# FFN weight and activation block sums: staging tiles in the scratch pool and the timetable of their producers

A Trainium2 kernel in Tile, reviewed for correctness before it was run.

## The reference

~~~python
import jax, jax.numpy as jnp
from jax import lax
import numpy as np
D_MODEL = 1024
BATCH = 1
SEQ = 512
DEPTH = 2
N_MIXERS = 2
EPS = 1e-6
LRU_WIDTH = 1280
LRU_BLOCKS = 10
LRU_BLOCK_W = LRU_WIDTH // LRU_BLOCKS
LRU_CONV = 4
LRU_C = 8.0
N_HEADS = 16
HEAD_DIM = 64
N_KV = 4
GROUP = N_HEADS // N_KV
N_BRANCH = 3
CMP_BLOCK = 32
CMP_STRIDE = 16
CMP_HIDDEN = 256
SEL_BLOCK = 64
N_SELECT = 8
WINDOW = 512
Q_BLOCK = 64
FORCED_BONUS = 1e4
NEG = -1e30
Q_COLS = N_HEADS * HEAD_DIM
KV_COLS = 2 * N_KV * HEAD_DIM
NSA_IN = Q_COLS + N_BRANCH * KV_COLS + N_BRANCH * N_HEADS
D_FF = 3072
FFN_CONV = 3
kernel_name = "hybrid_rglru_nsa_convffn"
def rmsnorm(x, g):
    xf = x.astype(jnp.float32)
    y = xf * lax.rsqrt(jnp.mean(xf * xf, axis=-1, keepdims=True) + EPS)
    return (y * g.astype(jnp.float32)).astype(x.dtype)
def causal_dwconv(x, w, b):
    K, C = w.shape
    y = lax.conv_general_dilated(x, w[:, None, :].astype(x.dtype), window_strides=(1,),
                                 padding=[(K - 1, 0)], dimension_numbers=('NWC', 'WIO', 'NWC'),
                                 feature_group_count=C)
    return y + b.astype(x.dtype)
def alibi_slopes():
    s = 2.0 ** (-8.0 * np.arange(1, N_HEADS + 1) / N_HEADS)
    return jnp.asarray(s, dtype=jnp.float32).reshape(N_KV, GROUP)
def masked_softmax(s, m):
    return jax.nn.softmax(jnp.where(m, s, NEG), axis=-1)
def rglru_mixer(x, w_in, conv_w, conv_b, gate_w, gate_b, a_param, w_out):
    B, S, _ = x.shape
    y_br, x_br = jnp.split(x @ w_in, 2, axis=-1)
    y_br = jax.nn.gelu(y_br)
    xc = causal_dwconv(x_br, conv_w, conv_b)
    xb = xc.reshape(B, S, LRU_BLOCKS, LRU_BLOCK_W)
    g = jnp.einsum('bsnc,gncd->gbsnd', xb, gate_w).reshape(2, B, S, LRU_WIDTH)
    g = jax.nn.sigmoid(g.astype(jnp.float32) + gate_b.astype(jnp.float32)[:, None, None, :])
    r_gate, i_gate = g[0], g[1]
    log_a = -LRU_C * r_gate * jax.nn.softplus(-a_param.astype(jnp.float32))
    a = jnp.exp(log_a)
    mult = jnp.sqrt(-jnp.expm1(2.0 * log_a))
    bterm = mult * i_gate * xc.astype(jnp.float32)
    def combine(left, right):
        a1, b1 = left
        a2, b2 = right
        return a1 * a2, a2 * b1 + b2
    _, h = lax.associative_scan(combine, (a, bterm), axis=1)
    return (h.astype(x.dtype) * y_br) @ w_out
def nsa_mixer(x, w_in, cmp_pos, cmp_w1, cmp_b1, cmp_w2, w_out):
    B, S, _ = x.shape
    dt = x.dtype
    f32 = jnp.float32
    proj = x @ w_in
    q = proj[..., :Q_COLS].reshape(B, S, N_KV, GROUP, HEAD_DIM).transpose(0, 2, 3, 1, 4)
    q = q * (HEAD_DIM ** -0.5)
    kv = proj[..., Q_COLS:Q_COLS + N_BRANCH * KV_COLS].reshape(B, S, N_BRANCH, 2, N_KV, HEAD_DIM)
    kv = kv.transpose(2, 3, 0, 4, 1, 5)
    gates = jax.nn.sigmoid(proj[..., Q_COLS + N_BRANCH * KV_COLS:].astype(f32))
    gates = gates.reshape(B, S, N_BRANCH, N_KV, GROUP).transpose(2, 0, 3, 4, 1)
    slopes = alibi_slopes()
    n_cmp = (S - CMP_BLOCK) // CMP_STRIDE + 1
    cmp_start = jnp.arange(n_cmp) * CMP_STRIDE
    tok_idx = cmp_start[:, None] + jnp.arange(CMP_BLOCK)[None, :]
    def compress(t, pos, w1, b1, w2):
        blk = (t[:, :, tok_idx] + pos.astype(dt)).reshape(B, N_KV, n_cmp, CMP_BLOCK * HEAD_DIM)
        return jax.nn.gelu(blk @ w1 + b1.astype(dt)) @ w2
    k_cmp = compress(kv[0, 0], cmp_pos[0], cmp_w1[0], cmp_b1[0], cmp_w2[0])
    v_cmp = compress(kv[0, 1], cmp_pos[1], cmp_w1[1], cmp_b1[1], cmp_w2[1])
    cmp_end = cmp_start + CMP_BLOCK - 1
    cmp_center = cmp_start.astype(f32) + (CMP_BLOCK - 1) / 2.0
    n_sel = S // SEL_BLOCK
    n_top = min(N_SELECT, n_sel)
    sel_j = jnp.arange(n_sel)
    overlap = ((cmp_start[:, None] < (sel_j[None, :] + 1) * SEL_BLOCK) &
               (cmp_start[:, None] + CMP_BLOCK > sel_j[None, :] * SEL_BLOCK)).astype(f32)
    k_blocks = kv[1, 0].reshape(B, N_KV, n_sel, SEL_BLOCK, HEAD_DIM)
    v_blocks = kv[1, 1].reshape(B, N_KV, n_sel, SEL_BLOCK, HEAD_DIM)
    gather = jax.vmap(jax.vmap(lambda blk, ix: blk[ix]))
    pad = ((0, 0), (0, 0), (WINDOW, 0), (0, 0))
    k_win = jnp.pad(kv[2, 0], pad)
    v_win = jnp.pad(kv[2, 1], pad)
    def query_block(q0):
        qc = lax.dynamic_slice_in_dim(q, q0, Q_BLOCK, axis=3)
        gc = lax.dynamic_slice_in_dim(gates, q0, Q_BLOCK, axis=4)
        t = q0 + jnp.arange(Q_BLOCK)
        tf = t.astype(f32)
        sl = slopes[:, :, None, None]
        m_c = cmp_end[None, :] <= t[:, None]
        s = jnp.einsum('bgrqd,bgcd->bgrqc', qc, k_cmp, preferred_element_type=f32)
        s = s - sl * (tf[:, None] - cmp_center[None, :])
        p_cmp = masked_softmax(s, m_c) * m_c
        o_cmp = jnp.einsum('bgrqc,bgcd->bgrqd', p_cmp.astype(dt), v_cmp)
        imp = jnp.einsum('bgrqc,cj->bgqj', p_cmp, overlap)
        cur = t // SEL_BLOCK
        forced = (sel_j[None, :] == 0) | (sel_j[None, :] == cur[:, None]) | (sel_j[None, :] == cur[:, None] - 1)
        future = sel_j[None, :] > cur[:, None]
        score = jnp.where(forced, FORCED_BONUS, jnp.where(future, -1.0, imp))
        _, idx = lax.top_k(score, n_top)
        kg = gather(k_blocks, idx).reshape(B, N_KV, Q_BLOCK, n_top * SEL_BLOCK, HEAD_DIM)
        vg = gather(v_blocks, idx).reshape(B, N_KV, Q_BLOCK, n_top * SEL_BLOCK, HEAD_DIM)
        pos = (idx[..., None] * SEL_BLOCK + jnp.arange(SEL_BLOCK)).reshape(B, N_KV, Q_BLOCK, n_top * SEL_BLOCK)
        dist = (t[:, None] - pos)[:, :, None]
        s = jnp.einsum('bgrqd,bgqkd->bgrqk', qc, kg, preferred_element_type=f32)
        s = s - sl * dist.astype(f32)
        p = masked_softmax(s, dist >= 0)
        o_sel = jnp.einsum('bgrqk,bgqkd->bgrqd', p.astype(dt), vg)
        kw = lax.dynamic_slice_in_dim(k_win, q0, WINDOW + Q_BLOCK, axis=2)
        vw = lax.dynamic_slice_in_dim(v_win, q0, WINDOW + Q_BLOCK, axis=2)
        pos_w = q0 - WINDOW + jnp.arange(WINDOW + Q_BLOCK)
        dist_w = t[:, None] - pos_w[None, :]
        m_w = (dist_w >= 0) & (dist_w < WINDOW) & (pos_w[None, :] >= 0)
        s = jnp.einsum('bgrqd,bgkd->bgrqk', qc, kw, preferred_element_type=f32)
        s = s - sl * dist_w.astype(f32)
        p = masked_softmax(s, m_w)
        o_win = jnp.einsum('bgrqk,bgkd->bgrqd', p.astype(dt), vw)
        o = (gc[0][..., None] * o_cmp.astype(f32) + gc[1][..., None] * o_sel.astype(f32)
             + gc[2][..., None] * o_win.astype(f32)).astype(dt)
        return o.transpose(0, 3, 1, 2, 4).reshape(B, Q_BLOCK, Q_COLS)
    starts = jnp.arange(S // Q_BLOCK) * Q_BLOCK
    o = lax.map(query_block, starts)
    o = o.transpose(1, 0, 2, 3).reshape(B, S, Q_COLS)
    return o @ w_out
def conv_ffn(x, w_in, conv_w, conv_b, w_out):
    a, b = jnp.split(x @ w_in, 2, axis=-1)
    a = causal_dwconv(a, conv_w, conv_b)
    return (jax.nn.gelu(a) * b) @ w_out
def setup_inputs(seed: int = 0) -> dict:
    key = jax.random.key(seed)
    ks = iter(jax.random.split(key, 32))
    n_a = len(range(0, DEPTH, N_MIXERS))
    n_b = len(range(1, DEPTH, N_MIXERS))
    def nrm(shape, scale):
        return jax.random.normal(next(ks), shape, jnp.float32) * scale
    def gain(shape):
        return 1.0 + nrm(shape, 0.05)
    x = nrm((BATCH, SEQ, D_MODEL), 1.0)
    lru_norm_g = gain((n_a, D_MODEL))
    lru_w_in = nrm((n_a, D_MODEL, 2 * LRU_WIDTH), D_MODEL ** -0.5)
    lru_conv_w = nrm((n_a, LRU_CONV, LRU_WIDTH), LRU_CONV ** -0.5)
    lru_conv_b = nrm((n_a, LRU_WIDTH), 0.02)
    lru_gate_w = nrm((n_a, 2, LRU_BLOCKS, LRU_BLOCK_W, LRU_BLOCK_W), LRU_BLOCK_W ** -0.5)
    lru_gate_b = nrm((n_a, 2, LRU_WIDTH), 0.1)
    a_c = jax.random.uniform(next(ks), (n_a, LRU_WIDTH), jnp.float32, 0.9, 0.999)
    s = a_c ** (1.0 / LRU_C)
    lru_a_param = jnp.log(s) - jnp.log1p(-s)
    lru_w_out = nrm((n_a, LRU_WIDTH, D_MODEL), LRU_WIDTH ** -0.5)
    nsa_norm_g = gain((n_b, D_MODEL))
    nsa_w_in = nrm((n_b, D_MODEL, NSA_IN), D_MODEL ** -0.5)
    nsa_cmp_pos = nrm((n_b, 2, CMP_BLOCK, HEAD_DIM), 0.1)
    nsa_cmp_w1 = nrm((n_b, 2, CMP_BLOCK * HEAD_DIM, CMP_HIDDEN), (CMP_BLOCK * HEAD_DIM) ** -0.5)
    nsa_cmp_b1 = nrm((n_b, 2, CMP_HIDDEN), 0.02)
    nsa_cmp_w2 = nrm((n_b, 2, CMP_HIDDEN, HEAD_DIM), CMP_HIDDEN ** -0.5)
    nsa_w_out = nrm((n_b, Q_COLS, D_MODEL), Q_COLS ** -0.5)
    ffn_norm_g = gain((DEPTH, D_MODEL))
    ffn_w_in = nrm((DEPTH, D_MODEL, 2 * D_FF), D_MODEL ** -0.5)
    ffn_conv_w = nrm((DEPTH, FFN_CONV, D_FF), FFN_CONV ** -0.5)
    ffn_conv_b = nrm((DEPTH, D_FF), 0.02)
    ffn_w_out = nrm((DEPTH, D_FF, D_MODEL), D_FF ** -0.5)
    final_norm_g = gain((D_MODEL,))
    return {"x": x, "lru_norm_g": lru_norm_g, "lru_w_in": lru_w_in, "lru_conv_w": lru_conv_w,
            "lru_conv_b": lru_conv_b, "lru_gate_w": lru_gate_w, "lru_gate_b": lru_gate_b,
            "lru_a_param": lru_a_param, "lru_w_out": lru_w_out, "nsa_norm_g": nsa_norm_g,
            "nsa_w_in": nsa_w_in, "nsa_cmp_pos": nsa_cmp_pos, "nsa_cmp_w1": nsa_cmp_w1,
            "nsa_cmp_b1": nsa_cmp_b1, "nsa_cmp_w2": nsa_cmp_w2, "nsa_w_out": nsa_w_out,
            "ffn_norm_g": ffn_norm_g, "ffn_w_in": ffn_w_in, "ffn_conv_w": ffn_conv_w,
            "ffn_conv_b": ffn_conv_b, "ffn_w_out": ffn_w_out, "final_norm_g": final_norm_g}
def reference(x, lru_norm_g, lru_w_in, lru_conv_w, lru_conv_b, lru_gate_w, lru_gate_b,
              lru_a_param, lru_w_out, nsa_norm_g, nsa_w_in, nsa_cmp_pos, nsa_cmp_w1,
              nsa_cmp_b1, nsa_cmp_w2, nsa_w_out, ffn_norm_g, ffn_w_in, ffn_conv_w,
              ffn_conv_b, ffn_w_out, final_norm_g):
    h = x
    for layer in range(DEPTH):
        mixer, j = layer % N_MIXERS, layer // N_MIXERS
        if mixer == 0:
            h = h + rglru_mixer(rmsnorm(h, lru_norm_g[j]), lru_w_in[j], lru_conv_w[j], lru_conv_b[j],
                                lru_gate_w[j], lru_gate_b[j], lru_a_param[j], lru_w_out[j])
        else:
            h = h + nsa_mixer(rmsnorm(h, nsa_norm_g[j]), nsa_w_in[j], nsa_cmp_pos[j], nsa_cmp_w1[j],
                              nsa_cmp_b1[j], nsa_cmp_w2[j], nsa_w_out[j])
        h = h + conv_ffn(rmsnorm(h, ffn_norm_g[layer]), ffn_w_in[layer], ffn_conv_w[layer],
                         ffn_conv_b[layer], ffn_w_out[layer])
    return rmsnorm(h, final_norm_g)
_drawn_inputs = setup_inputs
def setup_inputs(seed=0):
    import zlib
    import numpy as np
    out = dict(_drawn_inputs(seed))
    spreads = {}
    factors = {'lru_gate_b': 3.014, 'nsa_norm_g': 2.73, 'nsa_cmp_b1': 8.0, 'ffn_conv_b': 3.863}
    for name, (base, spread) in spreads.items():
        noise = np.random.default_rng([zlib.crc32(name.encode()), seed]).standard_normal(out[name].shape)
        drawn = base * np.exp(spread * noise) if base else spread * noise
        out[name] = __import__('jax').numpy.asarray(drawn.astype(out[name].dtype))
    for name, factor in factors.items():
        out[name] = (out[name] * factor).astype(out[name].dtype)
    return out
~~~

## The kernel before

This version deadlocked:

~~~text
DeadlockException: Deadlock detected!
Tile wa_1976 (needed by I-1977, InstDMACopy from kernel.py::545) is waiting for a slot of tag 'wa' (without tag= or offset=, a tile's tag is its name) of pool 'ffn_w0' (bufs=2); all of that tag's slots are held by wa_1723, wa_1845.
Tile sg_1911 (needed by I-1912, InstTensorTensor from kernel.py::555) is waiting for a slot of tag 'sg' (without tag= or offset=, a tile's tag is its name) of pool 'ffn_s0' (bufs=1); all of that tag's slots are held by sg_1803.
If the tiles on a line above must be live at the same time, raise bufs= for their tag or give some of them another tag.
  line 1271, in kernel: with tile.TileContext(nc) as tc:
~~~

Parts that the change does not touch are left out, as marked.

~~~python
from contextlib import ExitStack
import numpy as np
import concourse.bass as bass
import concourse.bacc as bacc
import concourse.tile as tile
from concourse import mybir
from concourse.bass_utils import run_bass_kernel_spmd
F32 = mybir.dt.float32
F32R = mybir.dt.float32r
AF = mybir.ActivationFunctionType
ALU = mybir.AluOpType
AX = mybir.AxisListType
NEG = -1e30
NT = 512
KD = 8
NB = 10
NF = 24
DMA = 3
SSQ = (1, 1, 1, 1)
GB = 2
RX = 2
WARM = 10
WLO, QLO, KLO, OLO = True, 'G', 'V', 'V'
KG = 3
NP = 10
UNITS = ((3, (0,)), (3, (1,)), (0, (0, 1)), (2, (0,)), (2, (1,)), (1, (0,)), (1, (1,)))
WIN = (4.4, 5.2, 3.5, 3.51, 4.01, 3.51, 3.87)
LEAD = (5.41, 3.11)
BASE = 8.05
LAT_S = (0.94, 1.84, 2.46, 3.19, 2.0)
LAT_V = (0.8, 1.6, 2.5)
LAT_O = (0.73, 1.59, 3.03, 4.43)
CMP, CMP0 = 6.65, 4.26
CDIST = 9.5
GAP = 0.75
EVAC = 0.72
FILL = (
# ... lines 38 to 57 left out
HP = 100
KA, DEF = 8, 5
SLOPE = [2.0 ** (-0.5 * (h + 1)) for h in range(16)]
P_LRUG, P_NSAG, P_FFNG, P_FING = 0, 8, 16, 32
P_CW, P_CB, P_GB, P_AP = 40, 80, 90, 110
P_FW, P_FB = 120, 264
P_B1, P_POS = 312, 316
P_END = 380
C_ID, C_D, C_DC, C_SC, C_ROW, C_ONE, C_SL = 0, 128, 640, 768, 776, 777, 778
C_END = 794
# ... lines 68 to 85 left out
class Trunk:
    def __init__(self, ctx, tc, a, stages):
# ... lines 88 to 91 left out
        ep = lambda **k: ctx.enter_context(tc.tile_pool(**k))
# ... lines 93 to 96 left out
    def ring(self, *banks):
        banks = list(banks)
        def new():
            banks.append(banks.pop(0))
            return self.pp.tile([128, NT], F32, name=f"bank{banks[-1]}")
# ... lines 102 to 122 left out
    def wtile(self, i, dt, name):
        if i % 3 == RX and self.wx_in(i):
            return self.wx.tile([128, 1024], dt, name=name + "x")
        return self.wp.tile([128, 1024], dt, name=name)
# ... lines 127 to 141 left out
    def w(self):
# ... lines 143 to 149 left out
        while self.wsp < min(i + 1 + self.spl, len(self.ws)):
            with self.tc.high_priority(offset=HP):
                self._split(self.wsp)
            self.wsp += 1
        return self.wt.pop(i)
    def ahead(self):
        if self.wsp < len(self.ws):
# ... lines 157 to 166 left out
    def proj(self, ps, w, xs, ks, nk=KD, M=128, off=0):
        hi, lo = w
        for j, k in enumerate(ks):
            xh, xl = xs[k]
            sl = slice(j * M, (j + 1) * M)
            self.mm3(ps, hi[:, sl], lo[:, sl], xh, xl, k == 0, k == nk - 1)
    def tact(self, out, in_, func, **k):
# ... lines 174 to 180 left out
        for d in deps:
            self.tc.add_manual_dep(ins, d, mybir.DependencyInfo(
                mybir.DependencyClass.NoSync, mybir.DependencyReason.DATA), reason="table order")
        self.tins.append(ins.name)
    def norm_begin(self, gcol):
        self.gcol = gcol
        self.ssum = self.np_.tile([128, NT], F32, name="ssum", bufs=1)
# ... lines 188 to 192 left out
    def norm_split(self, k):
        x = self.x[k]
        g = self.prm[:, self.gcol + k:self.gcol + k + 1]
        xh = self.cp.tile([128, NT], F32R, name=f"xh{k}")
        xl = self.cp.tile([128, NT], F32R, name=f"xl{k}")
        self.S.activation(xh, x, AF.Copy, scale=g)
        self.V.scalar_tensor_tensor(xl, x, g, xh.bitcast(F32), op0=ALU.mult, op1=ALU.subtract)
        self.xs[k] = (xh, xl)
    def norm_sq(self, k, first):
# ... lines 202 to 204 left out
        else:
            sq = self.np_.tile([128, NT], F32, name="sq")
            self.S.activation(sq, x, AF.Square)
            self.sq_eng.tensor_add(self.ssum, self.ssum, sq)
    def norm_finish(self, newps):
        T, V = self.T, self.V
# ... lines 211 to 217 left out
        v = self.np_.tile([128, 4], F32, name="nv", bufs=1)
        V.tensor_scalar(v, ps[:, :4], 1.0 / 1024.0, 1e-6, op0=ALU.mult, op1=ALU.add)
        self.rtok = self.np_.tile([128, 4], F32, name="rtok", bufs=1)
        self.G.tensor_tensor(self.rtok, v, self.mhalf, op=ALU.pow)
    def norm_spread(self, newps):
        T = self.T
# ... lines 224 to 227 left out
        self.rbc = self.np_.tile([128, NT], F32, name="rbc", bufs=1)
        self.S.activation(self.rbc, ps, AF.Copy)
    def start(self):
        nc, a = self.nc, self.a
        self.prm = self.cp.tile([128, P_END], F32, name="prm")
        self.cst = self.cp.tile([128, C_END], F32, name="cst")
        self.x = [self.cp.tile([128, NT], F32, name=f"x{k}") for k in range(KD)]
        self.plan()
        self.tins, self.tgrp, self.manual = [], None, False
        self.mhalf = self.cp.tile([128, 4], F32, name="mhalf")
        self.V.memset(self.mhalf, -0.5)
        warm = self.cp.tile([128, 4], F32, name="warm")
        self.S.activation(warm, self.mhalf, AF.Copy)
        self._dma(0)
        src, n, _ = self.ws[0]
        h0, h1 = slice(0, n // 2), slice(n // 2, n)
        nc.scalar.dma_start(self.prm[:, :P_CW], a["prm"][:, :P_CW])
        nc.sync.dma_start(self.wraw[0][:, h0], src[:, h0])
        for k in range(KD):
            nc.sync.dma_start(self.x[k], a["x"][k])
            if k == 1:
                nc.sync.dma_start(self.wraw[0][:, h1], src[:, h1])
            if k == 4:
                self._dma(1)
# ... lines 252 to 255 left out
    def warm_up(self, n):
        z = self.np_.tile([128, NT], F32R, name="ssum", bufs=1)
# ... lines 258 to 261 left out
    def run(self):
        wx = ExitStack()
        extra = lambda: wx.enter_context(self.tc.tile_pool(name="wx", bufs=1))
# ... lines 265 to 272 left out
        self.ssum2 = self.np_.tile([128, NT], F32, name="rbc", bufs=1)
        for k in range(KD):
            self.norm_split(k)
            if k < KG:
                sq = self.ssum2 if k == 0 else self.np_.tile([128, NT], F32, name="sq")
# ... lines 278 to 298 left out
        if seq[-1][:3] != "ffn":
            for _ in self.final(slice(0, NT), self.ring(0, 1)):
                pass
    def resid(self, m, ps, last=True):
# ... lines 303 to 307 left out
    def final(self, ts, newps, sq=None):
        T, V, prm = self.T, self.V, self.prm
        n = (ts.stop - ts.start) // 128
        parts = [self.ssum[:, ts]] + ([sq] if sq is not None else [])
        ps = newps()
        for t in range(n):
# ... lines 314 to 316 left out
        v = self.np_.tile([128, 4], F32, name="fv")
        V.tensor_scalar(v[:, :n], ps[:, :n], 1.0 / 1024.0, 1e-6, op0=ALU.mult, op1=ALU.add)
        rt = self.np_.tile([128, 4], F32, name="frt")
# ... lines 320 to 325 left out
        for k in range(KD):
            x = self.x[k][:, ts]
            if "raw" not in self.stages:
                V.scalar_tensor_tensor(x, x, prm[:, P_FING + k:P_FING + k + 1], ps[:, :128 * n],
                                       op0=ALU.mult, op1=ALU.mult)
            (self.nc.scalar if k % 2 else self.nc.sync).dma_start(self.a["out"][k][:, ts], x)
    def lru(self):
        S, V, G, T, prm = self.S, self.V, self.G, self.T, self.prm
        with ExitStack() as s:
            hp = s.enter_context(self.tc.tile_pool(name="lru_h", bufs=1))
            p = s.enter_context(self.tc.tile_pool(name="lru_t", bufs=2))
# ... lines 337 to 344 left out
            def yev(n):
                y[n] = hp.tile([128, NT], F32R, name=f"hh{n}").bitcast(F32)
                V.tensor_mul(y[n], py[n], self.rbc)
            def conv(n):
                xr = p.tile([128, NT], F32, name="xr")
                V.tensor_mul(xr, px[n], self.rbc)
                xc[n] = p.tile([128, NT], F32, name="xc", bufs=3)
                S.activation(xc[n], xr, AF.Identity, scale=col(P_CW + 30 + n), bias=col(P_CB + n))
                for k in (2, 1, 0):
                    d = 3 - k
                    V.scalar_tensor_tensor(xc[n][:, d:], xr[:, :NT - d], col(P_CW + 10 * k + n),
                                           xc[n][:, d:], op0=ALU.mult, op1=ALU.add)
                ch = p.tile([128, NT], F32R, name="ch")
                cl = p.tile([128, NT], F32R, name="cl")
                S.activation(ch, xc[n], AF.Copy)
                V.tensor_sub(cl, xc[n], ch.bitcast(F32))
                xcs[n] = (ch, cl)
            gw = {}
            def gate_w(n):
                raw = p.tile([128, 256], F32, name="graw", bufs=GB)
                self.nc.sync.dma_start(raw, self.a["lru_gate"][n])
                hi = p.tile([128, 256], F32R, name="ghi", bufs=GB)
                lo = p.tile([128, 256], F32R, name="glo", bufs=GB)
                S.activation(hi, raw, AF.Copy)
                V.tensor_sub(lo, raw, hi.bitcast(F32))
                gw[n] = (hi, lo)
            def gate_mm(n):
# ... lines 372 to 375 left out
                for j in range(2):
                    ps = newg()
                    sl = slice(128 * j, 128 * j + 128)
                    self.mm3(ps, hi[:, sl], lo[:, sl], *xcs[n], True, True)
                    pg[n].append(ps)
            def gate_act(n):
                r[n] = hp.tile([128, NT], F32R, name=f"hl{n}").bitcast(F32)
                ig[n] = p.tile([128, NT], F32, name="ig", bufs=6)
                self.tact(r[n], pg[n][0], AF.Sigmoid, bias=col(P_GB + n))
                self.tact(ig[n], pg[n][1], AF.Sigmoid, bias=col(P_GB + 10 + n))
                u[n] = p.tile([128, NT], F32, name="u", bufs=6)
                self.tact(u[n], r[n], AF.Tanh, scale=self.sp[:, 0, n:n + 1])
                self.G.tensor_mul(ig[n], ig[n], xc[n])
            def exps(ns):
                for n in ns:
                    self.tact(r[n], r[n], AF.Exp, scale=self.sp[:, 1, n:n + 1])
            def sqrts(ns):
                for n in ns:
                    sq[n] = p.tile([128, NT], F32, name="sqr", bufs=5)
# ... lines 395 to 406 left out
            def back3(n):
                hh = hp.tile([128, NT], F32R, name=f"hh{n}")
                hl = hp.tile([128, NT], F32R, name=f"hl{n}")
                S.activation(hh, u[n], AF.Copy)
                V.tensor_sub(hl, u[n], hh.bitcast(F32))
                hy[n] = (hh, hl)
# ... lines 413 to 431 left out
            for n in range(NB):
# ... lines 433 to 444 left out
                if n == 0:
                    self.norm_finish(newacc)
                    project(py, 1)
                    self.norm_spread(newacc)
                    self.sp = self.softplus(hp)
                    gate_w(0)
                yev(n)
                tick()
            def outp(ps, w, ks, off=0):
                hi, lo = w
                for j, k in enumerate(ks):
                    sl = slice(off + j * 128, off + j * 128 + 128)
                    self.mm3(ps, hi[:, sl], lo[:, sl], *hy[k], k == 0, k == NB - 1)
            conv(NB - 1)
# ... lines 459 to 478 left out
    def softplus(self, hp):
        V, S = self.V, self.S
        t = lambda nm: hp.tile([128, NB], F32, name="sp_" + nm)
        z, nz, mx, ab, ex = t("z"), t("nz"), t("mx"), t("ab"), t("ex")
        V.tensor_scalar(z, self.prm[:, P_AP:P_AP + NB], -1.0, None, op0=ALU.mult)
        V.tensor_scalar(mx, z, 0.0, None, op0=ALU.max)
        V.scalar_tensor_tensor(ab, z, -1.0, z, op0=ALU.mult, op1=ALU.max)
        self.tact(ex, ab, AF.Exp, scale=-1.0)
        d, q, q2, po = t("d"), t("q"), t("q2"), t("po")
        V.tensor_scalar(d, ex, 2.0, None, op0=ALU.add)
        V.reciprocal(d, d)
        V.tensor_mul(q, ex, d)
        V.tensor_mul(q2, q, q)
        V.tensor_scalar(po, q2, 2.0 / 17.0, 2.0 / 15.0, op0=ALU.mult, op1=ALU.add)
        for k in (13, 11, 9, 7, 5, 3, 1):
            V.tensor_mul(po, po, q2)
            V.tensor_scalar(po, po, 2.0 / k, None, op0=ALU.add)
        V.tensor_mul(po, po, q)
        V.tensor_add(po, po, mx)
        sp = hp.tile([128, 2, NB], F32, name="sp")
        V.tensor_scalar(sp[:, 0], po, 4.0, None, op0=ALU.mult)
        V.tensor_scalar(sp[:, 1], po, -8.0, None, op0=ALU.mult)
        return sp
    def ffn_x(self, j, sp, hp):
        S, V = self.S, self.V
        g = lambda k: self.prm[:, self.gcol + k:self.gcol + k + 1]
        raw = sp.tile([128, 2048], F32, name="sg")
        r3 = raw.rearrange("p (s c) -> p s c", c=256)
        blk = lambda i: raw[:, 256 * i:256 * i + 256]
        xv = lambda k: self.x[k].rearrange("p (s c) -> p s c", c=256)
        S.activation(r3[:, 0:8:7], xv(2 * j), AF.Copy, scale=g(2 * j))
        S.activation(r3[:, 3:6:2], xv(2 * j + 1), AF.Copy, scale=g(2 * j + 1))
        b11, d1, d2, b21, t3, b22, t4, b12 = (blk(i) for i in range(8))
        V.tensor_sub(d1, b11, b12)
        V.scalar_tensor_tensor(d2, b22, -1.0, d1, op0=ALU.mult, op1=ALU.subtract)
        V.tensor_sub(t3, b22, b12)
        V.scalar_tensor_tensor(t4, d2, -1.0, b21, op0=ALU.mult, op1=ALU.subtract)
        his, los = [], []
        for n, (c0, c1) in enumerate(((0, 512), (512, 1024), (1024, 1792))):
            if n < 2:
                hi = self.cp.tile([128, NT], F32R, name=f"xh{2 * j + n}")
                lo = self.cp.tile([128, NT], F32R, name=f"xl{2 * j + n}")
            else:
                hi = hp.tile([128, 768], F32R, name=f"xth{j}")
                lo = hp.tile([128, 768], F32R, name=f"xtl{j}")
            S.activation(hi, raw[:, c0:c1], AF.Copy)
            V.tensor_sub(lo, raw[:, c0:c1], hi.bitcast(F32))
            for c in range(0, c1 - c0, 256):
                his.append(hi[:, c:c + 256])
                los.append(lo[:, c:c + 256])
        return his, los
    def ffn(self, l):
        S, V, G, T, prm, tc = self.S, self.V, self.G, self.T, self.prm, self.tc
        col = lambda c: prm[:, c:c + 1]
        with ExitStack() as s:
            pool = lambda n, b: s.enter_context(tc.tile_pool(name=f"{n}{l}", bufs=b, reuse_waits="tile"))
            hp = pool("ffn_h", 1)
            p = pool("ffn_t", 2)
            ep = pool("ffn_e", 1)
            xp = pool("ffn_x", 1)
            ip = pool("ffn_w", 2)
            sp = pool("ffn_s", 1)
            newR, newW, newO = self.ring(0, 1), self.ring(2, 3), self.ring(4, 5, 6, 7)
            raws, sums, wts = {}, {}, {}
            def w_dma(f):
                raws[f] = ip.tile([128, 2048], F32, name="wa")
                self.nc.sync.dma_start(raws[f], self.a["ffn_in"][l, f])
                wts[f] = {}
            A11, A12, A22, A21 = (slice(512 * i, 512 * i + 512) for i in range(4))
            def w_sum(f, n):
                w = raws[f]
                if n == 0:
                    sums[f] = sp.tile([128, 2048], F32, name="sg")
                t = sums[f]
                s1, s2, s3, s4 = (t[:, 512 * i:512 * i + 512] for i in range(4))
                if n == 0:
                    G.tensor_add(s1, w[:, A21], w[:, A22])
                elif n == 1:
                    V.tensor_add(s2, s1, w[:, A11])
                elif n == 2:
                    G.tensor_add(s3, w[:, A11], w[:, A21])
                else:
                    V.tensor_add(s4, s2, w[:, A12])
            SPLIT = {"a": (0, 0, 1024), "s": (1, 0, 1024), "t": (1, 1024, 2048), "d": (0, 1024, 1536)}
            def w_src(f, k):
                src, c0, c1 = SPLIT[k]
                return (sums if src else raws)[f][:, c0:c1], c1 - c0
            def w_hi(f, k):
                src, n = w_src(f, k)
                hi = (ep if k == "d" else sp).tile([128, n], F32R, name="wh" + k)
                S.activation(hi, src, AF.Copy)
                wts[f][k] = [hi]
            def w_lo(f, k):
                src, n = w_src(f, k)
                lo = (ep if k == "d" else sp).tile([128, n], F32R, name="wl" + k)
                V.tensor_sub(lo, src, wts[f][k][0].bitcast(F32))
                wts[f][k].append(lo)
            def o_split(e, end):
                i = self.wsp
                if i >= min(end, len(self.ws)):
                    return
                if e == "S":
                    hi = self.wtile(i, F32R, "whi")
                    S.activation(hi, self.wraw[i], AF.Copy)
                    self.wt[i] = (hi,)
                else:
                    lo = self.wtile(i, F32R, "wlo")
                    hi = self.wt[i][0]
# ... lines 587 to 595 left out
            for n in range(4):
                w_sum(0, n)
            for k in "astd":
                w_hi(0, k)
                w_lo(0, k)
            w_dma(1)
            X = [self.ffn_x(j, sp, ep if j == 3 else xp) for j in range(KD // 2)]
# ... lines 603 to 610 left out
            PROD = {"P1": ("a", 0, 0), "Q5": ("s", 0, 1), "Q6": ("s", 512, 2), "P2": ("a", 512, 3),
                    "P7": ("t", 0, 4), "P3": ("t", 512, 5), "Q4": ("d", 0, 6)}
            def product(f, name, out, first, js=range(4)):
                k, c, b = PROD[name]
                wh, wl = wts[f][k]
                for j in js:
                    sl = slice(c + 128 * j, c + 128 * j + 128)
                    xh, xl = X[j][0][b], X[j][1][b]
                    mm = lambda w, x, st: T.matmul(out, w, x, start=st, stop=True, skip_group_check=True)
# ... lines 620 to 622 left out
            def in_step(f, t0):
                st = {}
                lo, hi = slice(0, 256), slice(256, 512)
                R = lambda: st["R"][:, lo]
                W = lambda c: st["W"][:, c]
                def pe(t, name, where, first=False, js=range(4)):
                    def run():
# ... lines 630 to 633 left out
                        product(f, name, R() if where == "R" else W(where), first, js)
                    at(t0 + t, "T", run)
                if f == 0:
                    pe(-.3, "P1", "R", True, range(3))
# ... lines 638 to 645 left out
                pe(4.1, "P2", lo, False, range(3, 4) if f == 0 else range(4))
                pe(O1, "P7", "R")
                pe(O1 + 1.37, "P3", hi)
                pe(O1 + 2.74, "Q4", "R")
                def first():
                    st["a"] = p.tile([128, NT], F32, name="a")
                    S.activation(st["a"][:, lo], R(), AF.Copy)
                def q5():
                    st["c"] = p.tile([128, 256], F32, name="c")
                    S.activation(st["c"], W(hi), AF.Copy)
                at(t0 + 1.5, "S", first)
                at(t0 + 2.9, "S", q5)
                at(t0 + 4.3, "S", lambda: S.activation(st["a"][:, hi], R(), AF.Copy))
                e = t0 + O1 + 1.5
                at(e, "V", lambda: V.tensor_add(st["c"], R(), st["c"]))
                e += 1.4
# ... lines 662 to 664 left out
                def tap():
                    st["t"] = p.tile([128, NT], F32, name="t")
                    S.activation(st["t"], st["a"], AF.Identity, scale=col(c + 48), bias=col(P_FB + 24 * l + f))
                def conv(k):
                    d = 2 - k
# ... lines 670 to 675 left out
                at(e + 5.0, "G", lambda: G.tensor_mul(st["t"], st["t"], self.rbc))
                def out1(half):
                    ts = lo if half == 0 else hi
                    V.scalar_tensor_tensor(st["a"][:, ts], R() if half == 0 else st["c"], -1.0, st["t"][:, ts],
                                           op0=ALU.mult, op1=ALU.mult)
                at(e + 6.8, "V", lambda: out1(0))
                at(e + 7.2, "V", lambda: out1(1))
                def hhi():
                    hh = hp.tile([128, NT], F32R, name=f"fh{f % 8}")
                    S.activation(hh, st["a"], AF.Copy)
                    h[f] = [hh]
                def hlo():
                    hl = hp.tile([128, NT], F32R, name=f"fl{f % 8}")
                    V.tensor_sub(hl, st["a"], h[f][0].bitcast(F32))
                    h[f].append(hl)
                at(e + 7.7, "S", hhi)
                at(e + 8.5, "V", hlo)
                n = f + 1
                if n < NF:
                    if n + 1 < NF:
                        at(t0 + 1.6, "P", lambda: w_dma(n + 1))
                    at(t0 - 2.6, "G", lambda: w_sum(n, 0))
                    at(t0 - .9, "V", lambda: w_sum(n, 1))
                    at(t0 - .8, "G", lambda: w_sum(n, 2))
                    at(t0 + 1.0, "V", lambda: w_sum(n, 3))
                    for k, t in (("s", 4.6), ("a", 5.9), ("t", O1 + 2.9), ("d", O1 + 4.3)):
                        at(t0 + t, "S", lambda k=k: w_hi(n, k))
                        at(t0 + t + 1.1, "V", lambda k=k: w_lo(n, k))
            o, ow = {}, {}
            def o_mm(g, m, fs, ts=slice(0, NT)):
                hi, lo = ow[m // 2]
                for i in fs:
                    sl = slice(512 * (m % 2) + 128 * i, 512 * (m % 2) + 128 * i + 128)
                    hh, hl = h[4 * g + i]
                    self.mm3(o[m][:, :ts.stop - ts.start], hi[:, sl], lo[:, sl], hh[:, ts], hl[:, ts],
                             i == 0, i == 3)
            def o_step(g, m, t):
                def run():
                    if m % 2 == 0:
                        ow[m // 2] = self.wt.pop(self.wi)
                        self.wi += 1
                    o[m] = newO()
                    o_mm(g, m, range(4))
                at(t, "T", run)
                at(t + 2.95, "V", lambda: self.resid(m, o[m], last=False))
            wb, t0 = self.wi, 0.
            for f in range(NF):
                g = f // 4 - 1
                late = f % 4 == 0
                O1 = 5.5 + (2.75 if g >= 0 and not late else 0)
                in_step(f, t0)
                if g >= 0:
                    for e in range(2):
                        o_step(g, 2 * (f % 4) + e, t0 + (5.5 if e == 0 and not late else O1 + 4.1 + 2.75 * (e if late else 0)))
                    at(t0 + 5.6, "S", lambda f=f: o_split("S", wb + f - 2))
                    at(t0 + 6.8, "V", lambda f=f: o_split("V", wb + f - 2))
                t0 += 9.6 + (5.5 if g >= 0 else 0)
            at(4.0, "P", o_load)
            at(3.0, "T", lambda: self.norm_finish(newO))
# ... lines 735 to 754 left out
            if self.last:
                m = KD - 1
                fin = iter(())
                for hf in range(2):
                    ts = slice(256 * hf, 256 * hf + 256)
                    o[m] = newO()
                    o_mm(g, m, range(2), ts)
                    next(fin, None)
                    o_mm(g, m, range(2, 4), ts)
                    V.tensor_add(self.x[m][:, ts], o[m][:, :256], self.x[m][:, ts])
                    sq = self.np_.tile([128, NT], F32, name="sq")
                    S.activation(sq[:, :256], self.x[m][:, ts], AF.Square)
                    fin = self.final(ts, newO, sq[:, :256])
                for _ in fin:
                    pass
    def nsa_plan(self):
# ... lines 771 to 777 left out
        w += [(a["nsa_out"][h, m], 1024, True) for h in range(2) for m in range(KD // 2)]
        return w
    def nsa(self):
        S, V, G, T, prm, cst = self.S, self.V, self.G, self.T, self.prm, self.cst
        tc, a = self.tc, self.a
        with ExitStack() as s:
            kp = s.enter_context(tc.tile_pool(name="nsa_k", bufs=1))
            qp = s.enter_context(tc.tile_pool(name="nsa_q", bufs=4))
            K2h = [kp.tile([128, 2, NT], F32R, name=f"K2h{g}") for g in range(4)]
            K2l = [kp.tile([128, 2, NT], F32R, name=f"K2l{g}") for g in range(4)]
            V2 = kp.tile([128, 4, 2, 4, 128], F32R, name="V2")
            Kc = kp.tile([128, 4, 32], F32, name="Kc")
            Vc = kp.tile([128, 4, 128], F32R, name="Vc")
            gtok = kp.tile([128, 4, 48], F32, name="gtok")
            Q = {}
            def project():
                ps = newacc()
                self.proj(ps, self.w(), self.xs, range(KD))
                return ps
            def q_parts(m, ps, e="V"):
                st = {}
                sub = V.tensor_sub if e == "V" else self.G.tensor_sub
                def qn():
                    st["qn"] = qp.tile([128, NT], F32, name="qn", bufs=1)
                    V.scalar_tensor_tensor(st["qn"], ps(), cst[:, C_SC + m:C_SC + m + 1], self.rbc,
                                           op0=ALU.mult, op1=ALU.mult)
                def ahi():
                    qa = Q[2 * m] = qp.tile([128, NT], F32R, name="qa")
                    S.activation(qa[:64], st["qn"][:64], AF.Copy)
                def bhi():
                    qb = Q[2 * m + 1] = qp.tile([128, NT], F32R, name="qb")
                    S.activation(qb[64:], st["qn"][64:], AF.Copy)
                def alo():
                    qa = Q[2 * m]
                    sub(qa[64:], st["qn"][:64], qa[:64].bitcast(F32))
                def blo():
                    qb = Q[2 * m + 1]
                    sub(qb[:64], st["qn"][64:], qb[64:].bitcast(F32))
                return [(0, "V", qn), (1, "S", ahi), (2, "S", bhi), (2, e, alo), (3, e, blo)]
            def k_parts(br, j, ps, e="V"):
                st = {}
                sub = V.tensor_sub if e == "V" else self.G.tensor_sub
                def kn():
                    st["kn"] = qp.tile([128, NT], F32, name="qn", bufs=1)
                    V.tensor_mul(st["kn"], ps(), self.rbc)
                def hi(gg, o):
                    S.activation(K2h[2 * j + gg][64 * o:64 * o + 64, br], st["kn"][64 * gg:64 * gg + 64], AF.Copy)
                def lo(gg, o):
                    g = 2 * j + gg
# ... lines 827 to 829 left out
                for n, (gg, o) in enumerate(((0, 0), (1, 1), (0, 1), (1, 0))):
                    r.append((1 + n, "S", lambda gg=gg, o=o: hi(gg, o)))
                    r.append((2 + n, e, lambda gg=gg, o=o: lo(gg, o)))
                return r
            def q_tile(m):
                ps = project()
# ... lines 836 to 842 left out
            cp = cs.enter_context(tc.tile_pool(name="nsa_c", bufs=1))
            newT, newS, newO, afill = (self.ring(*b) for b in ((4, 5, 6), (2, 3), (0, 1), (7,)))
            newacc = self.ring(4, 5, 6, 7)
            Gt = [cp.tile([128, 16, 4, 31], F32, name=f"G{kv}") for kv in range(2)]
# ... lines 847 to 850 left out
            for kv in range(2):
                for j in range(2):
                    ps = first[j] if kv == 0 else project()
                    t0 = cp.tile([128, NT], F32, name="t0", bufs=2)
                    V.tensor_mul(t0, ps, self.rbc)
                    tv = t0.rearrange("p (c l) -> p l c", l=16)
                    for gg in range(2):
                        b = 64 * gg
                        for par in range(2):
                            ob = 64 * par
                            for hf in range(2):
                                src = tv[b:b + 64, par::2, hf:hf + 31]
                                pc = P_POS + 32 * kv + 16 * par + 8 * hf
                                pos = prm[b:b + 64, pc:pc + 8].unsqueeze(2).to_broadcast([64, 8, 31])
                                eng = V if hf == 0 else G
                                eng.tensor_add(Gt[kv][ob:ob + 64, 8 * hf:8 * hf + 8, 2 * j + gg, :],
                                               src, pos)
            w1 = []
            def load_w1(n):
                w1.append(cp.tile([128, 1024], F32, name="w1", bufs=4))
# ... lines 871 to 873 left out
            w2 = cp.tile([128, 512], F32, name="w2")
            self.nc.sync.dma_start(w2, a["cmp_w2"])
            pv = [newS(), newS(), newO(), newO()]
            for c in range(4):
                hi, lo = self.w()
                for kk in range(2):
                    k = 2 * c + kk
                    xh, xl = self.xs[k]
                    sl = slice(512 * kk, 512 * kk + 512)
                    for t in range(4):
                        ts = slice(128 * t, 128 * t + 128)
                        T.matmul(pv[t], xh[:, ts], hi[:, sl], start=(k == 0), stop=False)
                        T.matmul(pv[t], xh[:, ts], lo[:, sl], start=False, stop=False)
                        T.matmul(pv[t], xl[:, ts], hi[:, sl], start=False, stop=(k == 7))
            for t in range(4):
                rt = self.rtok[:, t:t + 1]
                pvv = pv[t].rearrange("p (b g d) -> p b g d", b=2, g=4)
                hi = V2[:, t, :, :, 0:64]
                S.activation(hi, pvv, AF.Copy, scale=rt)
                V.scalar_tensor_tensor(V2[:, t, :, :, 64:128], pvv, rt, hi.bitcast(F32),
                                       op0=ALU.mult, op1=ALU.subtract)
            hi, lo = self.w()
            pg = newacc()
            for k in range(KD):
                xh, xl = self.xs[k]
                sl = slice(48 * k, 48 * k + 48)
                self.mm3(pg[:48], hi[:, sl], lo[:, sl], xh, xl, k == 0, k == 7)
            gT = qp.tile([128, NT], F32, name="qn", bufs=1)
# ... lines 902 to 912 left out
            for kv in range(2):
                pm = [newacc() for _ in range(2)]
                for c in range(4):
                    raw = w1.pop(0)
                    if 4 * kv + c + 4 < 8:
                        load_w1(4 * kv + c + 4)
                    for jj in range(4):
                        j = 4 * c + jj
                        for m in range(2):
                            T.matmul(pm[m][:, :124], raw[:, 256 * jj + 128 * m:256 * jj + 128 * m + 128],
                                     Gt[kv][:, j].rearrange("p g c -> p (g c)"),
                                     start=(j == 0), stop=(j == 15))
                hd = cp.tile([128, 2, 4, 32], F32, name=f"hid{kv}")
# ... lines 926 to 931 left out
            for m in range(2):
                T.matmul(pk[:, :128], w2[:, 128 * m:128 * m + 128],
                         hid[0][:, m].rearrange("p g c -> p (g c)"), start=(m == 0), stop=(m == 1))
            S.activation(Kc.rearrange("p g c -> p (g c)"), pk[:, :128], AF.Copy)
            q_tile(0)
            hv4 = cp.tile([128, 2, 4, 4, 32], F32, name="hv4")
# ... lines 938 to 944 left out
            pkv = pk[:, :256].rearrange("p (g d) -> p g d", g=4)
            S.activation(Vc[:, :, :64], pkv, AF.Copy)
            V.tensor_sub(Vc[:, :, 64:], pkv, Vc[:, :, :64].bitcast(F32))
            q_tile(1)
            cs.close()
            ap_ = s.enter_context(tc.tile_pool(name="nsa_a", bufs=2))
            newP = lambda dt: ap_.tile([128, NT], dt, name="P", bufs=NP)
# ... lines 952 to 960 left out
            def compressed(g, s0, d):
# ... lines 962 to 969 left out
                def copy():
                    st["xt"] = self.np_.tile([128, NT], F32, name="sq")
                    S.activation(st["xt"], st["pt"], AF.Copy)
                def back():
                    st["pc"] = afill()
                    for i in range(4):
                        ts = slice(128 * i, 128 * i + 128)
                        T.transpose(st["pc"][:, ts], st["xt"][:, ts], self.ident)
                def add():
                    st["X"] = ap_.tile([128, NT], F32, name="X", bufs=1)
                    dt = cst[:, C_DC:C_DC + 128].rearrange("p (i c) -> p i c", c=32)
                    V.tensor_add(v4(st["X"]), v4(st["pc"]), dt.unsqueeze(2).to_broadcast([128, 4, 4, 32]))
                def mx():
                    st["mx"] = ap_.tile([128, 16], F32, name="mx", bufs=1)
# ... lines 984 to 990 left out
                def norm():
                    sm = st["sm"] = ap_.tile([128, 4, 4], F32, name="smc", bufs=1)
                    V.reduce_sum(sm.rearrange("p i r -> p (i r)"), v3(st["X"]), axis=AX.X)
                    V.reciprocal(sm, sm)
                    V.tensor_mul(sm, sm, gtok[:, :, 4 * g:4 * g + 4])
                def scale():
                    sm = st["sm"].rearrange("p i r -> p (i r)").unsqueeze(2)
                    self.G.tensor_mul(v3(st["X"]), v3(st["X"]), sm.to_broadcast([128, 16, 32]))
# ... lines 999 to 1005 left out
                def hi():
                    ph = ap_.tile([128, NT], F32R, name="ch", bufs=1)
                    S.activation(ph, st["pt"], AF.Copy)
                    Pc[g] = [ph]
                def lo():
                    pl = ap_.tile([128, NT], F32R, name="cl", bufs=1)
# ... lines 1012 to 1021 left out
                at(s0 + 7.5, "V", norm)
                at(s0 + 8.5, "G", scale)
                assert d >= s0 + CDIST + .5, (d, s0)
                at(d, "T", tr)
                at(d + 1, "S", hi)
                at(d + 2, "V", lo)
            def scores(g, i, brs, steps):
                n = 128 * (i + 1)
                m = len(brs)
                per = 4 // (m * (i + 1)) or 1
                qs = slice(128 * i, 128 * i + 128)
                st = {}
                for br in brs:
                    Ps[g, i, br] = []
                def cols(r, br):
                    o = n * (m * (r % per) + br - brs[0])
                    return slice(o, o + n)
                def qk(b):
                    st["sp", b] = newS()
                    for r in range(b * per, b * per + per):
                        lq = Q[4 * g + r][:, qs]
                        so = st["sp", b][:, n * m * (r % per):n * m * (r % per + 1)]
                        bs = slice(brs[0], brs[-1] + 1)
                        T.matmul(so, lq, K2h[g][:, bs, :n], start=True, stop=False)
                        T.matmul(so, lq, K2l[g][:, bs, :n], start=False, stop=True)
                def red(b):
                    if b == 0:
                        st["sm"] = ap_.tile([128, 2, 4], F32, name="sm", bufs=3)
                        st["nm"] = ap_.tile([128, 2, 4], F32, name="nm")
                        st["c"] = ap_.tile([128, 2, 4], F32, name="c", bufs=3)
                    pt = newP(F32)
                    for r in range(b * per, b * per + per):
                        for br in brs:
                            sl = cols(r, br)
                            Ps[g, i, br].append(pt[:, sl])
                            V.tensor_tensor_reduce(pt[:, sl], st["sp", b][:, sl],
                                                   cst[:, C_D + 384 - 128 * i:C_D + 512], -SLOPE[4 * g + r],
                                                   3e38, ALU.add, ALU.min, accum_out=st["nm"][:, br, r:r + 1])
# ... lines 1060 to 1084 left out
            def values(u, steps):
# ... lines 1086 to 1093 left out
                def hi(kt):
                    st["h", kt] = ap_.tile([128, NT], F32R, name="ph", bufs=3)
                    S.activation(st["h", kt], st["t", kt], AF.Copy)
                def lo(kt):
                    st["l", kt] = self.np_.tile([128, NT], F32R, name="sq")
# ... lines 1099 to 1119 left out
                def tmp():
                    st["tmp"] = self.np_.tile([128, 4, 128], F32, name="ssum", bufs=1)
                    S.activation(st["tmp"][:64], pov()[64:], AF.Copy)
                def add():
                    st["o"] = ap_.tile([128, 2, 128], F32, name="Ou", bufs=1)
                    for e in range(2):
                        V.tensor_add(st["o"][64 * e:64 * e + 64], pov()[:64, e::2], st["tmp"][:64, e::2])
                def ohi():
                    if g not in oT:
                        pl_, hn, ln = (ap_, f"oh{g}", f"ol{g}") if g < 2 else (kp, f"K2h{g - 2}", f"K2l{g - 2}")
                        oT[g] = (pl_.tile([128, 2, NT], F32R, name=hn, bufs=1),
                                 pl_.tile([128, 2, NT], F32R, name=ln, bufs=1))
# ... lines 1132 to 1139 left out
            def proj_in(kind, x):
                def run(t0, t1):
                    st = {}
                    steps = [t0 + GAP + (t1 - t0 - 2 * GAP) * k / (KD - 1) for k in range(KD)]
# ... lines 1144 to 1162 left out
            def proj_out(hf, m, newps):
                def run(t0, t1):
                    st = {}
                    steps = [t0 + GAP + (t1 - t0 - 2 * GAP) * k / 3 for k in range(4)]
# ... lines 1167 to 1262 left out
def kernel(**inputs):
    nc = bacc.Bacc("TRN2", target_bir_lowering=False, num_devices=1)
    arrays, a = {}, {}
    for name, v in pack(inputs).items():
        arrays[f"in_{name}_dram"] = v
        a[name] = nc.dram_tensor(f"in_{name}_dram", v.shape, mybir.dt.from_np(v.dtype),
                                 kind="ExternalInput").ap()
    a["out"] = nc.dram_tensor("out_0_dram", (8, 128, 512), F32, kind="ExternalOutput").ap()
# ... lines 1271 to 1276 left out
~~~

## The change

The FFN computes each input projection as seven Winograd block products, which need sums of weight blocks and of activation blocks before the hi/lo float32r split. The change gives the sums two half-size staging tiles, `sgs` for the first two sums and `sgt` for the last two, so that each half can be refilled once its own split is done. `ffn_x` uses the same two tags. The four `w_sum` steps move later and the `d` split slightly earlier, so that a new sum is issued only after the old one has been split. SBUF use stays the same.

~~~diff
--- before.py
+++ after.py
@@ -501,15 +501,14 @@
         return sp
     def ffn_x(self, j, sp, hp):
         S, V = self.S, self.V
         g = lambda k: self.prm[:, self.gcol + k:self.gcol + k + 1]
-        raw = sp.tile([128, 2048], F32, name="sg")
-        r3 = raw.rearrange("p (s c) -> p s c", c=256)
-        blk = lambda i: raw[:, 256 * i:256 * i + 256]
-        xv = lambda k: self.x[k].rearrange("p (s c) -> p s c", c=256)
-        S.activation(r3[:, 0:8:7], xv(2 * j), AF.Copy, scale=g(2 * j))
-        S.activation(r3[:, 3:6:2], xv(2 * j + 1), AF.Copy, scale=g(2 * j + 1))
+        raw = [sp.tile([128, 1024], F32, name="sg" + e) for e in "st"]
+        blk = lambda i: raw[i // 4][:, 256 * (i % 4):256 * (i % 4) + 256]
         b11, d1, d2, b21, t3, b22, t4, b12 = (blk(i) for i in range(8))
+        lo, hi = slice(0, 256), slice(256, 512)
+        for b, k, ts in ((b12, 0, hi), (b11, 0, lo), (b22, 1, hi), (b21, 1, lo)):
+            S.activation(b, self.x[2 * j + k][:, ts], AF.Copy, scale=g(2 * j + k))
         V.tensor_sub(d1, b11, b12)
         V.scalar_tensor_tensor(d2, b22, -1.0, d1, op0=ALU.mult, op1=ALU.subtract)
         V.tensor_sub(t3, b22, b12)
         V.scalar_tensor_tensor(t4, d2, -1.0, b21, op0=ALU.mult, op1=ALU.subtract)
@@ -520,10 +519,11 @@
                 lo = self.cp.tile([128, NT], F32R, name=f"xl{2 * j + n}")
             else:
                 hi = hp.tile([128, 768], F32R, name=f"xth{j}")
                 lo = hp.tile([128, 768], F32R, name=f"xtl{j}")
-            S.activation(hi, raw[:, c0:c1], AF.Copy)
-            V.tensor_sub(lo, raw[:, c0:c1], hi.bitcast(F32))
+            src = raw[c0 // 1024][:, c0 % 1024:c0 % 1024 + c1 - c0]
+            S.activation(hi, src, AF.Copy)
+            V.tensor_sub(lo, src, hi.bitcast(F32))
             for c in range(0, c1 - c0, 256):
                 his.append(hi[:, c:c + 256])
                 los.append(lo[:, c:c + 256])
         return his, los
@@ -546,24 +546,23 @@
                 wts[f] = {}
             A11, A12, A22, A21 = (slice(512 * i, 512 * i + 512) for i in range(4))
             def w_sum(f, n):
                 w = raws[f]
+                if n % 2 == 0:
+                    sums[f, "st"[n // 2]] = sp.tile([128, 1024], F32, name="sg" + "st"[n // 2])
+                one = lambda i: sums[f, "st"[i // 2]][:, 512 * (i % 2):512 * (i % 2) + 512]
                 if n == 0:
-                    sums[f] = sp.tile([128, 2048], F32, name="sg")
-                t = sums[f]
-                s1, s2, s3, s4 = (t[:, 512 * i:512 * i + 512] for i in range(4))
-                if n == 0:
-                    G.tensor_add(s1, w[:, A21], w[:, A22])
+                    G.tensor_add(one(0), w[:, A21], w[:, A22])
                 elif n == 1:
-                    V.tensor_add(s2, s1, w[:, A11])
+                    V.tensor_add(one(1), one(0), w[:, A11])
                 elif n == 2:
-                    G.tensor_add(s3, w[:, A11], w[:, A21])
+                    G.tensor_add(one(2), w[:, A11], w[:, A21])
                 else:
-                    V.tensor_add(s4, s2, w[:, A12])
-            SPLIT = {"a": (0, 0, 1024), "s": (1, 0, 1024), "t": (1, 1024, 2048), "d": (0, 1024, 1536)}
+                    V.tensor_add(one(3), one(1), w[:, A12])
             def w_src(f, k):
-                src, c0, c1 = SPLIT[k]
-                return (sums if src else raws)[f][:, c0:c1], c1 - c0
+                if k in "st":
+                    return sums[f, k], 1024
+                return (raws[f][:, :1024], 1024) if k == "a" else (raws[f][:, A22], 512)
             def w_hi(f, k):
                 src, n = w_src(f, k)
                 hi = (ep if k == "d" else sp).tile([128, n], F32R, name="wh" + k)
                 S.activation(hi, src, AF.Copy)
@@ -693,13 +692,13 @@
                 n = f + 1
                 if n < NF:
                     if n + 1 < NF:
                         at(t0 + 1.6, "P", lambda: w_dma(n + 1))
-                    at(t0 - 2.6, "G", lambda: w_sum(n, 0))
-                    at(t0 - .9, "V", lambda: w_sum(n, 1))
-                    at(t0 - .8, "G", lambda: w_sum(n, 2))
-                    at(t0 + 1.0, "V", lambda: w_sum(n, 3))
-                    for k, t in (("s", 4.6), ("a", 5.9), ("t", O1 + 2.9), ("d", O1 + 4.3)):
+                    at(t0 - 1.4, "G", lambda: w_sum(n, 0))
+                    at(t0 + .3, "V", lambda: w_sum(n, 1))
+                    at(t0 + .1, "G", lambda: w_sum(n, 2))
+                    at(t0 + 1.8, "V", lambda: w_sum(n, 3))
+                    for k, t in (("s", 4.6), ("a", 5.9), ("t", O1 + 2.9), ("d", O1 + 4.2)):
                         at(t0 + t, "S", lambda k=k: w_hi(n, k))
                         at(t0 + t + 1.1, "V", lambda k=k: w_lo(n, k))
             o, ow = {}, {}
             def o_mm(g, m, fs, ts=slice(0, NT)):
~~~

## The check

The check is the build for the chip, then a run in the instruction-level simulator with its race detector on. The run must end, and the outputs must be finite and agree with the reference within bounds. The ways it can end:

A. it passes
B. a data race: two accesses to the same memory (SBUF, PSUM or DRAM) that nothing orders, a PSUM bank conflict among them
C. a semaphore race: a wait that different increments can meet, or an increment or clear that is not ordered with a wait and can change what the wait sees
D. deadlock or hang: instructions wait on each other for ever, whether the build finds the cycle, the simulator stops, or the run times out
E. NaN or inf turns up in an output or on the way
F. wrong values: finite, but they differ from the reference by more than the check allows
G. a read of memory that was never written or still holds another tile's data, or an access out of bounds
H. the build refuses the kernel: no space, an operand or instruction that the hardware rules do not allow, or a check of the builder such as low-precision accumulation
I. the chip stops the program with an error

## The review, before the run

**Old cycle.** In step f=0 the split `w_lo(1,"t")` was listed on V at 0+5.5+2.9+1.1 = 9.5. `w_sum(2,0)` at 9.6−2.6 = 7.0 wanted the only `sg` slot. `w_sum(2,1)` on V at 8.7 depended on it and stood ahead of 9.5. With V following the list, the slot could never be freed. `wa` for f=3 then waited on `w_lo(1,"d")`, also behind on V. Both lines of the message fit.

**New slots, relative to t0 of step f, n=f+1, shortest spacing 9.6 with O1=5.5.**
- `sgs`: first written by G at −1.4 and last read by `w_lo(n,"s")` at 5.7. The next first write is at 9.6−1.4 = 8.2. Safe.
- `sgt`: first written by G at 0.1 and last read by `w_lo(n,"t")` at 9.5. The next first write is at 9.7. The margin is 0.2 in list order, the thinnest of all, but the order is right.
- `wa`, two slots: last read by `w_lo(n,"d")` at 5.5+4.2+1.1 = 10.8. `w_dma(n+2)` comes at 11.2. Safe.
- Steps f≥4 are 15.1 apart. With O1=8.25 the last `sgt` read is 12.25 against 15.2, and the last `wa` read is 13.55 against 16.7. The steps with f%4==0 keep O1=5.5. Safe.
- `whd`/`wld`: `Q4` uses them at O1+2.74 and the new write is at O1+4.2. `wht` has `P3` at O1+1.37 against O1+2.9. `wha` has `P2` at 4.1 against 5.9. Safe.

**Producers before consumers.** `one(0)` is written at −1.4 and read by `w_sum(n,1)` at 0.3. `one(1)` is read by `w_sum(n,3)` at 1.8. `w_hi(n,"s")` follows at 4.6 and `w_hi(n,"t")` at O1+2.9. `w_dma(n)` is listed a step earlier, and for n=1 it is issued before the timetable.

**Second writer of `sgt`.** `V.tensor_add(one(3), one(1), w[:, A12])` does not depend on G's first write of that tile. The old tile's last reader is `w_lo(n-1,"t")`, also on V, and it already waited for S's `w_hi`. Tile makes V's write on the old tile's bytes wait for that tile's users, so V cannot overwrite data still being read.

**`ffn_x`.** Old blocks 0 and 7 held the low and high halves of `x[2j]`; blocks 3 and 5 held those of `x[2j+1]`. The new loop writes the same halves to `b11, b12, b21, b22`. Blocks 0–3 are in `raw[0]` and 4–7 in `raw[1]`. The ranges 0–512, 512–1024 and 1024–1792 map to `raw[0]` twice and to `raw[1][:, 0:768]`; none straddles the tiles. Every block read has been written. The slices `lo, hi` are used before the names are rebound. The next j's first write waits on V splits listed earlier.

**Indices and signs.** `A22` is columns 1024–1536, the old `d` range. `s` holds s1|s2 and `t` holds s3|s4, matching offsets 0 and 512 in `PROD`. Reading the second output half as negated makes the seven products the Winograd set: R gathers P1, +P6, +P7, −P4 with evacuations between, and `out1` undoes the sign with −1.0.

**PSUM.** Unchanged. `P2` goes into the low half of W without `start`. That relies on an earlier `start` in the bank having cleared its written-bits, as the Trainium skill's page "PSUM — Partial Sum Buffer" describes. The split f==0 ordering is not shown.

**Space and numerics.** Two 1024-column tiles replace one of 2048, so the pool does not grow. The arithmetic is the same hi/lo three-product scheme. All eight selection blocks are chosen at this length, so no top-k flip is possible.

**Least trust.** The `sgt` handover at 9.5 against 9.7. After that, later FFN steps (f≥4, output interleaving, the tail) that the earlier deadlock kept from being scheduled, with some lines not shown.

Chances: A 82%, B 2%, C 1%, D 8%, E 1%, F 3%, G 1%, H 2%, I 0%.

Forecast: A.

## The result

The version produced NaN or inf.

~~~text
output 0 (1, 512, 1024): relative error nan (under 2e-2 is asked for); farthest at (0, 0, 0): nan for 0.1210012212395668; 262144 of 524288 elements are not finite
~~~

## The repair

A later version passed the same check. Against the failing version:

~~~diff
--- before.py
+++ after.py
@@ -754,18 +754,19 @@
             if self.last:
                 m = KD - 1
                 fin = iter(())
                 for hf in range(2):
                     ts = slice(256 * hf, 256 * hf + 256)
                     o[m] = newO()
                     o_mm(g, m, range(2), ts)
                     next(fin, None)
                     o_mm(g, m, range(2, 4), ts)
+                    next(fin, None)
                     V.tensor_add(self.x[m][:, ts], o[m][:, :256], self.x[m][:, ts])
                     sq = self.np_.tile([128, NT], F32, name="sq")
                     S.activation(sq[:, :256], self.x[m][:, ts], AF.Square)
                     fin = self.final(ts, newO, sq[:, :256])
                 for _ in fin:
                     pass
     def nsa_plan(self):
         a = self.a
         i = lambda m: (a["nsa_in"][m], 1024, True)
~~~

## Why

**The fault.** It lies in the last FFN's tail, which the change did not touch:

`fin = iter(())`
`for hf in range(2):` … `o_mm(g, m, range(2), ts)` / `next(fin, None)` / `o_mm(g, m, range(2, 4), ts)` … `fin = self.final(ts, newO, sq[:, :256])`
`for _ in fin: pass`

`final` is a generator: `run` drives it with `for _ in self.final(slice(0, NT), self.ring(0, 1))`. Its stores, `dma_start(self.a["out"][k][:, ts], x)`, sit in its closing loop over `k`, which is shown whole and holds no `yield`. Every `yield` therefore lies in the left-out lines before that loop. The stores are issued only when the generator is driven past its last `yield`.

**Trip by trip.**
- hf=0: `next(fin, None)` acts on `iter(())` and does nothing. At the end of the trip `fin` becomes the generator for tokens 0–255, with none of its body run.
- hf=1: the single `next(fin, None)` runs that generator to its first `yield` and stops before the stores. Then `fin = self.final(...)` rebinds the name to the generator for tokens 256–511. The first one is dropped, and the rest of its body never runs.
- After the loop, `for _ in fin` drives only the second generator to its end.

The eight stores of the first half, and the normalisation before them, are never traced. No instruction is missing an operand, so the build has nothing to refuse. The output's DRAM for those tokens is never written, and the simulator fills such memory with NaN.

**The arithmetic.** Eight tiles × 128 partitions × 256 tokens = 262144, the reported count out of 524288. The reported point (0, 0, 0) lies in the first half.

**The repair.** The one added line is a second `next(fin, None)` after `o_mm(g, m, range(2, 4), ts)`. At hf=0 it again acts on the empty iterator. At hf=1 it resumes the first half's generator after its `yield` and runs it to the end, so its stores are issued before `fin` is rebound. The default `None` absorbs the end of the generator. This is a cure: the missing instructions now exist. Because the later version passed, two `next` calls are enough, so exactly one `yield` is reached in each of the tail's calls of `final`.

A loop that exhausts the old `fin` before rebinding it would not depend on the number of yields (not run).

**Not involved.** The `sgs`/`sgt` tiles, the new `ffn_x` and the moved `w_sum` times have nothing to do with the NaN. The run got as far as the output comparison, so they did cure the deadlock. The tail stood in the deadlocked version as well, where the build never got far enough for it to show.

**Not settled.** The message gives a count and one position, not the full set of bad elements. Where in the left-out lines the `yield` stands is not shown. Neither changes the account, since the added line alone turns the failure into a pass.

## On a chip

Yes, it would do harm on a chip: the stores for half the tokens are not in the program at all, so those output bytes would keep whatever DRAM held before. This rests on the code; NaN as the visible sign comes from the simulator's fill, and what a chip's buffer would hold instead is not shown.

## The review in hindsight

The review followed the changed lines closely, and its finding that the deadlock was gone held: the run reached the output comparison.

It missed the fault at "After that, later FFN steps (f≥4, output interleaving, the tail) that the earlier deadlock kept from being scheduled, with some lines not shown." That names the region and then leaves it. It reports no check of the tail's loop, although the deadlocked build gave no evidence about it.

The tail loop itself was printed. Three shown facts pointed to the fault. `for _ in self.final(...)` in `run`, with a body that ends without a `return`, shows that `final` is a generator. Its output stores come in its last loop, after any place a `yield` could be. The tail calls `next(fin, None)` once on the first generator and then overwrites `fin`. One `next` on a fresh generator stops at its first reached `yield`, so, if any `yield` is reached at all, the first half's stores could not be traced. Counting the output stores, eight expected for each half, would have given eight for the second half and none for the first.

The same count would have moved weight to E, which received 1%, since unwritten output memory reads as NaN.

## What to carry to other kernels

When a kernel emits instructions from Python generators, count the `next` calls each generator object receives before its name is rebound, and compare with its yields plus one; a generator dropped early loses its remaining instructions, and the build need not complain. Check separately that every slice of the output gets a store. After a change that cures a deadlock, review the unchanged code too, because the deadlocked version never ran it. When the count of non-finite elements equals a whole number of stored slices, check for missing stores as well as for bad arithmetic.
